# A change to a kernel

A Trainium2 kernel in Tile. Each change is traced through the code before it is run; then its result is given, and at the end why.

## The inputs

From the reference program:

~~~python
D_MODEL = 1024
BATCH = 1
SEQ = 256
DEPTH = 2
CHUNK = 64
D_FF = 2816
MIX_W = 256
N_BRANCH = 4
S5_GROUPS = 16
S5_GROUP_CH = MIX_W // S5_GROUPS
S5_STATE = 64
POOL_WINDOWS = (2, 4, 8, 16)
POOL_GROUP_CH = MIX_W // len(POOL_WINDOWS)
RW_HEAD = 64
RW_HEADS = MIX_W // RW_HEAD
RW_W_RANK = 64
RW_A_RANK = 64
RW_G_RANK = 128
RW_GN_EPS = 64e-5
CONV_W = 3
NORM_EPS = 1e-6
SPLIT_POINTS = tuple(MIX_W * i for i in range(1, 9))
IN_WIDTH = 8 * MIX_W + N_BRANCH * D_MODEL
kernel_name = 'hybrid_gated_s5_pool_rwkv7_shortconv_macaron'
~~~

The reference program's inputs, by name, type and shape:

~~~text
x: float32 [1, 256, 1024]
ffn1_norm: float32 [2, 1024]
ffn1_w_gate: float32 [2, 1024, 2816]
ffn1_w_up: float32 [2, 1024, 2816]
ffn1_w_down: float32 [2, 2816, 1024]
mix_norm: float32 [2, 1024]
w_in: float32 [2, 1024, 6144]
s5_lambda_re: float32 [2, 16, 64]
s5_lambda_im: float32 [2, 16, 64]
s5_log_dt: float32 [2, 16]
s5_b_re: float32 [2, 16, 64, 16]
s5_b_im: float32 [2, 16, 64, 16]
s5_c_re: float32 [2, 16, 16, 64]
s5_c_im: float32 [2, 16, 16, 64]
s5_d: float32 [2, 256]
s5_w_glu: float32 [2, 256, 256]
pool_w: float32 [2, 4, 64, 64]
pool_scale: float32 [2, 256]
rwkv_mu_rkv: float32 [2, 3, 256]
rwkv_mu_wag: float32 [2, 3, 1024]
rwkv_w0: float32 [2, 256]
rwkv_w1: float32 [2, 1024, 64]
rwkv_w2: float32 [2, 64, 256]
rwkv_a0: float32 [2, 256]
rwkv_a1: float32 [2, 1024, 64]
rwkv_a2: float32 [2, 64, 256]
rwkv_g1: float32 [2, 1024, 128]
rwkv_g2: float32 [2, 128, 256]
rwkv_k_k: float32 [2, 256]
rwkv_k_a: float32 [2, 256]
rwkv_r_k: float32 [2, 4, 64]
rwkv_ln_w: float32 [2, 256]
rwkv_ln_b: float32 [2, 256]
conv_w: float32 [2, 3, 256]
w_branch: float32 [2, 4, 256, 1024]
w_out: float32 [2, 1024, 1024]
ffn2_norm: float32 [2, 1024]
ffn2_w_gate: float32 [2, 1024, 2816]
ffn2_w_up: float32 [2, 1024, 2816]
ffn2_w_down: float32 [2, 2816, 1024]
final_norm: float32 [1024]
~~~

## The kernel

This version passes the check below. Parts that the changes do not touch are left out, as marked.

~~~python
import math
from contextlib import ExitStack
import concourse.bass as bass
import concourse.tile as tile
from concourse import mybir
from concourse._compat import with_exitstack
F32 = mybir.dt.float32
F32R = mybir.dt.float32r
BF16 = mybir.dt.bfloat16
AF = mybir.ActivationFunctionType
ALU = mybir.AluOpType
PSUM = bass.MemoryType.PSUM
DRAM = bass.MemoryType.DRAM
D = 1024
F = 2816
S = 256
L = 2
MW = 256
G = 16
GC = 16
ST = 64
C = 64
NCH = S // C
EM05 = math.exp(-0.5)
MAGIC = 12582912.0
CONST_COLS = {}
def _const_layout():
    off = 0
    for name, n in (("ident", 128), ("mask", 128), ("blkones", 128), ("blk2", 2), ("id64", 64),
                    ("lvl", 6 * 64), ("invc", 32), ("winv", 2), ("sgn", 1)):
        CONST_COLS[name] = (off, n)
        off += n
    return off
NCONST = _const_layout()
NRAW = 5
NWP = 4
NE = 22
NF = 4
NB = 4
NG = 4
def wA(n=1):
    return ("A", n, 0)
def wC(n=1):
    return ("C", n, 0)
def wB(n=0, banks=0):
    return ("B", n, banks)
def wT(n=1):
    return ("T", n, 0)
def wM(n=1, banks=0):
    return ("M", n, banks)
class Flow:
    def __init__(self, nwp):
        self.steps = []
        self.units = []
        self.threads = []
        self.nwp = nwp
        self.now = -1
        self.ticks = 0
        self.banks = NB
        self.hold = 2
    def step(self, fn, units=(), work=True):
        for u in units:
            if u not in self.units:
                self.units.append(u)
            u.last = len(self.steps)
        self.steps.append((fn, tuple(units), work))
    def spawn(self, gen):
        self.threads.append([None, gen])
        self._advance(self.threads[-1])
    def _advance(self, th):
        try:
            ph, n, banks = next(th[1])
        except StopIteration:
            self.threads.remove(th)
            return
        th[0] = (ph, (self.ticks if ph in "TM" else self.now) + n, banks)
    def _run(self, phase):
        again = True
        while again:
            again = False
            for th in list(self.threads):
# ... lines 82 to 84 left out
                if ph == phase and at <= (self.ticks if ph in "TM" else self.now) and banks <= self.banks:
                    self._advance(th)
                    if ph == "M":
                        return
                    again = True
    def tick(self):
        self.ticks += 1
        self._run("T")
        self._run("M")
    def _finish(self, n):
        while self.nfin < n:
            self.units[self.nfin].finish()
            self.nfin += 1
    def _convert(self):
        self._finish(self.nconv)
        while True:
            while self.nload < min(len(self.units), self.nfin + NRAW) and self.units[self.nload].can_load():
                self.units[self.nload].load()
# ... lines 103 to 134 left out
def trunk_kernel(ctx: ExitStack, tc: tile.TileContext, a, out, dbg=None):
    nc = tc.nc
    ve, sc, gp, pe = nc.vector, nc.scalar, nc.gpsimd, nc.tensor
    sp = nc.sync
    per = ctx.enter_context(tc.tile_pool(name="per", bufs=1))
    raw = ctx.enter_context(tc.tile_pool(name="raw", bufs=NRAW))
    wp = ctx.enter_context(tc.tile_pool(name="wp", bufs=NWP))
    scr = ctx.enter_context(tc.tile_pool(name="scr", bufs=1))
    small = ctx.enter_context(tc.tile_pool(name="small", bufs=2))
    dram = ctx.enter_context(tc.tile_pool(name="dram", bufs=1, space=DRAM))
    pa = ctx.enter_context(tc.tile_pool(name="pa", bufs=4, space=PSUM))
    pp = ctx.enter_context(tc.tile_pool(name="pp", bufs=NB, space=PSUM))
# ... lines 147 to 149 left out
    cst = per.tile([128, NCONST], F32, name="cst")
    x = [per.tile([128, D], F32, name=f"x{t}") for t in range(2)]
    def cc(name):
        o, n = CONST_COLS[name]
        return cst[:, o:o + n]
    ident = cc("ident")
    sgn = cc("sgn")
    cmin = per.tile([128, 8], F32, name="cmin")
    xh = per.tile([128, 8, S], F32R, name="xh")
    xl = per.tile([128, 8, S], F32R, name="xl")
    def xs(tl, t):
        return tl[:, :, t * 128:(t + 1) * 128]
    def bank(name="pb"):
        assert fl.banks > 0
        fl.banks -= 1
        return pp.tile([128, 512], F32, name=name, tag="pb")
    def free(n=1):
        fl.banks += n
        assert fl.banks <= NB
    def acc():
        return pa.tile([128, 512], F32, name="acc", tag="acc")
    def split(dh, dl, src, eng=ve):
        sc.activation(dh, src, AF.Copy)
        eng.tensor_tensor(out=dl, in0=src, in1=dh.bitcast(F32), op=ALU.subtract)
    def tt(o, i0, i1, op=ALU.mult, eng=ve):
        eng.tensor_tensor(out=o, in0=i0, in1=i1, op=op)
    def block(pool, nk, n, dt, name):
        return pool.tile([128, 1024], dt, name=name, tag=name)[:, :nk * n].rearrange("p (k f) -> p k f", k=nk)
    class Unit:
        def __init__(self, W, k0, nk, c0, n, eng=ve):
            self.spec = (W, k0, nk, c0, n)
            self.k0, self.nk, self.eng = k0, nk, eng
        def can_load(self):
            return True
        def load(self):
            W, k0, nk, c0, n = self.spec
            self.r = block(raw, nk, n, F32, "raw")
            sp.dma_start(out=self.r,
                         in_=W[k0 * 128:(k0 + nk) * 128, c0:c0 + n].rearrange("(k p) f -> p k f", p=128))
        def convert(self):
            W, k0, nk, c0, n = self.spec
            self.h = block(wp, nk, n, F32R, "wh")
            self.l = block(wp, nk, n, F32R, "wl")
            sc.activation(self.h, self.r, AF.Copy)
        def finish(self):
            tt(self.l, self.r, self.h.bitcast(F32), ALU.subtract, eng=self.eng)
    def mm3(ps, lh, ll, wh, wl, first, last):
        pe.matmul(ps, lhsT=lh, rhs=wh, start=first, stop=False)
        pe.matmul(ps, lhsT=lh, rhs=wl, start=False, stop=False)
        pe.matmul(ps, lhsT=ll, rhs=wh, start=False, stop=last)
    def mmu(ps, lh, ll, u, ktot):
        for k in range(u.nk):
            kk = u.k0 + k
            mm3(ps, lh(kk), ll(kk), u.h[:, k], u.l[:, k], kk == 0, kk == ktot - 1)
            fl.tick()
    def transposes(b, src, nb):
        for j in range(nb):
            pe.transpose(b[:, j * 128:(j + 1) * 128], src[:, j * 128:(j + 1) * 128], ident)
    def lxh(t):
        return lambda k: xh[:, k, t * 128:(t + 1) * 128]
    def lxl(t):
        return lambda k: xl[:, k, t * 128:(t + 1) * 128]
    rstd = {}
    def square_sum(t, hf, ss):
        junk = scr.tile([128, 512], BF16, name="junk", tag="junk")
        sc.activation(junk, x[t][:, hf * 512:(hf + 1) * 512], AF.Square, scale=1.0 / math.sqrt(D),
                      accum_out=ss[:, hf:hf + 1])
    def rsqrt_mean(t, ss):
        rs = small.tile([128, 1], F32, name=f"rs{t}", tag=f"rs{t}")
        gp.tensor_scalar(rs, ss[:, 0:1], ss[:, 1:2], 1e-6, op0=ALU.add, op1=ALU.add)
        gp.tensor_tensor(out=rs, in0=rs, in1=cmin[:, 0:1], op=ALU.pow)
        rstd[t] = rs
    def update(t, hf, p, scale):
        xx = x[t][:, hf * 512:(hf + 1) * 512]
        if scale == 1.0:
            tt(xx, p, xx, ALU.add)
        else:
            ve.scalar_tensor_tensor(out=xx, in0=p, scalar=scale, in1=xx, op0=ALU.mult, op1=ALU.add)
    def next_input(t, hf, p, scale, ss, gain):
# ... lines 229 to 235 left out
        xg = scr.tile([128, 4, 128], F32, name="xg", tag="xg", bufs=2)
# ... lines 237 to 249 left out
    def last_norm(t, hf, p, scale, ss):
# ... lines 251 to 253 left out
        if not hf:
            update(t, hf, p, scale)
            square_sum(t, hf, ss)
            pre = fin["pre"][t] = small.tile([128, 1], F32, name=f"pre{t}", tag=f"pre{t}")
# ... lines 258 to 260 left out
        s2 = small.tile([128, 2], F32, name=f"s2{t}", tag=f"s2{t}")
        for e in range(2):
            cs = slice(e * 256, e * 256 + 256)
            ve.scalar_tensor_tensor(out=xx[1][:, cs], in0=p[:, cs], scalar=scale, in1=xx[1][:, cs], op0=ALU.mult, op1=ALU.add)
            junk = scr.tile([128, 512], BF16, name="junk", tag="junk")
            sc.activation(junk[:, cs], xx[1][:, cs], AF.Square, scale=1.0 / math.sqrt(D), accum_out=s2[:, e:e + 1])
        rs = small.tile([128, 1], F32, name=f"rs{t}", tag=f"rs{t}")
        gp.tensor_scalar(rs, s2[:, 0:1], s2[:, 1:2], fin["pre"][t], op0=ALU.add, op1=ALU.add)
        gp.tensor_tensor(out=rs, in0=rs, in1=cmin[:, 0:1], op=ALU.pow)
        for h in range(2):
            xn = fin["pool"].tile([128, 512], F32, name="xn", tag="xn", bufs=4)
# ... lines 272 to 276 left out
    def later(n, gen):
        yield wA(n)
        yield from gen
    def down(W, nk, lh, ll, scale, gain):
        P = {}
        ss = {}
        def go(t, hf, u):
            def f():
                if (t, hf) not in P:
                    P[t, hf] = acc()
                    if t not in ss:
                        ss[t] = small.tile([128, 2], F32, name=f"ss{t}", tag=f"ss{t}")
                mmu(P[t, hf], lh(t), ll(t), u, nk)
                if u.k0 + u.nk == nk:
                    args = (t, hf, P[t, hf], scale, ss[t])
                    spawn(next_input(*args, gain) if gain else last_norm(*args))
            fl.step(f, [u])
        pooled = (1, 3, (0, 0), (2, 0)) if nk == 8 else ()
        def unit(i, k0, hf):
            return Unit(W, k0, 2, hf * 512, 512, gp if i in pooled else ve)
# ... lines 297 to 310 left out
    def ffn(l, which, final=False, extra=None, first=None):
        Wg, Wu, Wd = (a[f"ffn{which}_w_{n}"][l] for n in ("gate", "up", "down"))
        st = {}
        es = ExitStack()
        def enter():
            fp = es.enter_context(tc.tile_pool(name=f"ffn{l}{which}", bufs=1))
            st["fp"] = fp
            st["hh"] = [fp.tile([128, F // 128, 128], F32R, name=f"hh{t}") for t in range(2)]
            st["hl"] = [fp.tile([128, F // 128, 128], F32R, name=f"hl{t}") for t in range(2)]
            if final:
                fin["pool"] = fp
                fin["pre"] = {}
                fin["gb"] = fp.tile([128, D], F32, name="gb")
# ... lines 324 to 332 left out
        def act(t, pg, n, sl):
            yield wA(1)
            sg = st["fp"].tile([128, 512], F32, name="sg", tag="sg", bufs=2)
            sc.activation(sg[:, :n], pg[:, :n], AF.Silu, scale=rstd[t])
            sl[t] = sg
        def hid(t, pu, c0, n, sl):
            yield wA(1)
            sg = sl[t]
            hd = st["fp"].tile([128, 512], F32, name="hd", tag="hd", bufs=2)
# ... lines 342 to 354 left out
            def go(w, t, u, P=P, sl=sl, c0=c0, n=n):
                def f():
                    if (w, t) not in P:
                        P[w, t] = acc()
                    mmu(P[w, t][:, :n], lxh(t), lxl(t), u, 8)
                    if u.k0 + u.nk == 8:
                        spawn(act(t, P[w, t], n, sl) if w == 0 else hid(t, P[w, t], c0, n, sl))
                fl.step(f, [u])
# ... lines 363 to 377 left out
    vec = per.tile([128, 156], F32, name="vec")
# ... lines 379 to 414 left out
    def col(l, name, i=0):
        r, n = vrow[name]
        return vec[:, r + l * n + i:r + l * n + i + 1]
    LG = L * G
    s5t = {}
    def s5_discretise(tp):
        keep = ("ar", "ai", "cfr", "cfs", "m8", "c8", "s8")
        room = []
        for nm_, n_ in (("vb", 16), ("vt", 18), ("ca", 18)):
            big = tp.tile([128, n_, LG], F32, name="d_" + nm_, tag=nm_)
            room += [big[:, i] for i in range(n_)]
        def T(nm):
            if nm in keep:
                return per.tile([128, LG], F32, name="s5_" + nm, tag="s5_" + nm)
            return room.pop()
        lam = tp.tile([64, 2, ST], F32, name="lam")
# ... lines 431 to 434 left out
        gp.dma_start(out=ldt, in_=a["s5_log_dt"].rearrange("l g -> (l g)").partition_broadcast(128))
# ... lines 436 to 458 left out
        def mul(o, p_, q_):
            tt(o, p_, q_)
            return o
# ... lines 462 to 473 left out
        ve.tensor_scalar(r, r, 0.25, None, op0=ALU.mult)
# ... lines 475 to 479 left out
        ve.scalar_tensor_tensor(out=s, in0=s, scalar=1.0, in1=r, op0=ALU.add, op1=ALU.mult)
# ... lines 481 to 484 left out
        ve.tensor_scalar(c, c, 1.0, None, op0=ALU.add)
        t1 = T("t1")
        def double(s_, c_):
            mul(t1, s_, s_)
            ve.scalar_tensor_tensor(out=s_, in0=s_, scalar=2.0, in1=c_, op0=ALU.mult, op1=ALU.mult)
            ve.tensor_scalar(c_, t1, -2.0, 1.0, op0=ALU.mult, op1=ALU.add)
        for _ in range(2):
# ... lines 492 to 494 left out
        den, inv = T("den"), T("inv")
# ... lines 496 to 502 left out
        ve.scalar_tensor_tensor(out=pi, in0=li, scalar=-1.0, in1=inv, op0=ALU.mult, op1=ALU.mult)
# ... lines 504 to 518 left out
        for _ in range(3):
            double(s8, c8)
        s5t.update(ar=ar, ai=ai, cfr=cfr, cfs=cfs, m8=m8, c8=c8, s8=s8)
    def s5_prepare(l, tp):
# ... lines 523 to 527 left out
        LS = per.tile([128, G, 128], F32, name="LS", tag="LS")
        CA = per.tile([128, G, GC, 8], F32, name="CA", tag="CA")
        LK = per.tile([128, G, GC, 8], F32, name="LK", tag="LK")
        TC = per.tile([128, G, 32], F32, name="TC", tag="TC")
        TS = per.tile([128, G, 32], F32, name="TS", tag="TS")
        R8 = per.tile([128, G, 32], F32, name="R8", tag="R8")
        s5t[l] = dict(LS=LS, CA=CA, LK=LK, TC=TC, TS=TS, R8=R8)
        def tp_(o, i0, i1, op=ALU.mult):
            gp.tensor_tensor(out=o, in0=i0, in1=i1, op=op)
        Bb = tp.tile([128, 2, G, GC], F32, name="Bb", tag="Bb")
        for half, nm in ((0, "re"), (1, "im")):
# ... lines 539 to 541 left out
        Cr = tp.tile([128, 2, 3, ST], F32, name="Cr", tag="LKt")
        for k_, nm in ((0, "re"), (1, "im"), (2, "re")):
            sp.dma_start(out=Cr[:, :, k_], in_=a[f"s5_c_{nm}"][l].rearrange("(a g) h p -> (g h) a p", a=2))
        pw = tp.tile([128, 4, G, 9], F32, name="pw", tag="pw")
        tmp = tp.tile([128, 2, G, 16], F32, name="pwt", tag="pwt")
        PR, PI, PIS, PIN = (pw[:, i] for i in range(4))
# ... lines 548 to 551 left out
        def cmul_into(dr, di, n, br, bi, er, ei):
            sh = [128, G, n]
            e_r, e_i = er.to_broadcast(sh), ei.to_broadcast(sh)
            t1, t2 = tmp[:, 0, :, :n], tmp[:, 1, :, :n]
            tp_(t1, bi, e_i)
            tp_(t2, br, e_i)
            tp_(dr, br, e_r)
            tp_(di, bi, e_r)
            tp_(dr, dr, t1, ALU.subtract)
            tp_(di, di, t2, ALU.add)
# ... lines 562 to 578 left out
        gp.tensor_scalar(TS, TS, sgn, None, op0=ALU.mult)
        gp.tensor_copy(R8, s5t["m8"][:, gs].unsqueeze(2).to_broadcast([128, G, 32]))
        gp.memset(R8[:, :, 0:1], 0.0)
        BB = tp.tile([128, 2, G, GC], F32, name="BB", tag="BB")
        bt = tp.tile([128, G, GC], F32, name="bt", tag="kp")
# ... lines 584 to 592 left out
        X = tp.tile([128, 2, G, GC], F32, name="X", tag="X")
# ... lines 594 to 604 left out
        for q in range(4):
            qs = slice(4 * q, 4 * q + 4)
            q2 = slice(4 * (q % 2), 4 * (q % 2) + 4)
            if q % 2 == 0:
                kp = tp.tile([16, 8, 128], F32, name="kp", tag="kp")
                LKt = tp.tile([128, 8, 8, GC], F32, name="LKt", tag="LKt")
                gp.memset(LKt, 0.0)
            vb = tp.tile([128, 4, GC, 8], F32, name="vb", tag="vb")
            vt = tp.tile([128, 4, GC, 9], F32, name="vt", tag="vt")
            ca = tp.tile([128, 4, GC, 9], F32, name="ca", tag="ca")
# ... lines 615 to 617 left out
                def pwr(t_):
                    return t_[:, g, 7::-1].unsqueeze(1).to_broadcast(s3)
                def bb(i):
                    return BB[:, i, g].unsqueeze(2).to_broadcast(s3)
# ... lines 622 to 655 left out
    def mixer(l):
        es_ = ExitStack()
        st = {}
        def et(shape, nm, dt=F32):
            return st["mp"].tile(shape, dt, name=nm, tag="e", bufs=NE)
        def ft(shape, nm):
            return st["mp"].tile(shape, F32, name=nm, tag="f", bufs=NF)
        def e2(nm):
            return et([128, 2, S], nm)
        def enter():
            st["mp"] = es_.enter_context(tc.tile_pool(name=f"mix{l}", bufs=1))
            spawn(rwkv())
            spawn(conv())
            spawn(s5())
            spawn(pool())
# ... lines 671 to 673 left out
        def tm_evac(P, t, ev):
            ev[t] = et([128, 512], "tm")
            sc.activation(ev[t], P[t], AF.Copy, scale=rstd[t])
        def to_channels(ev, q, name):
            b = bank(name).rearrange("p (j t) -> p j t", j=2)
            for t in range(2):
                for j in range(2):
                    pe.transpose(b[:, j, t * 128:(t + 1) * 128], ev[t][:, (2 * q + j) * 128:(2 * q + j + 1) * 128], ident)
            got[name] = b
        def cols(names, mk):
            P = {}
            ev = {}
            def tm(t):
                yield wA(1)
                tm_evac(P, t, ev)
                if t == 0:
                    return
                for q in range(2):
                    yield wM(4 - 2 * q, 1)
                    to_channels(ev, q, names[q])
            def go(t, u):
                def f():
                    if t not in P:
                        P[t] = acc()
                    mmu(P[t], lxh(t), lxl(t), u, 8)
                    if u.k0 == 6:
                        spawn(tm(t))
                fl.step(f, [u])
            for k0 in range(0, 8, 2):
                u = mk(k0)
                for t in range(2):
                    go(t, u)
        def win(c0):
            return lambda k0: Unit(Win, k0, 2, c0, 512)
        class LowRank:
            nk = 2
            def __init__(self, k0):
                self.k0 = k0
            def can_load(self):
                return l in mu1
            def load(self):
                k0 = self.k0
                r = self.r = block(raw, 2, 512, F32, "raw")
                cols_ = ((0, 64), (64, 64), (128, 128))
                for nm, (c0, n) in zip(("w1", "a1", "g1"), cols_):
                    sp.dma_start(out=r[:, :, c0:c0 + n],
                                 in_=a[f"rwkv_{nm}"][l][k0 * 128:(k0 + 2) * 128].rearrange("(k p) f -> p k f", p=128))
                for i, (c0, n) in enumerate(cols_):
                    m_ = mu1[l][:, 8 * i + k0:8 * i + k0 + 2]
                    tt(r[:, :, 256 + c0:256 + c0 + n], r[:, :, c0:c0 + n],
                       m_.unsqueeze(2).to_broadcast([128, 2, n]), eng=gp)
            def convert(self):
                self.h = block(wp, 2, 512, F32R, "wh")
                self.l = block(wp, 2, 512, F32R, "wl")
                sc.activation(self.h, self.r, AF.Copy)
            def finish(self):
                tt(self.l, self.r, self.h.bitcast(F32), ALU.subtract)
        def until(name):
            while name not in got:
                yield wA(1)
        Y = {}
        def ysplit(b, src):
            h, lo = et([128, 2, S], f"yh{b}", F32R), et([128, 2, S], f"yl{b}", F32R)
            split(h, lo, src)
            Y[b] = (h, lo)
        def dump(nm, src):
            if dbg is not None and l == 0:
                sp.dma_start(out=dbg[nm].rearrange("(j p) t -> p j t", p=128), in_=src)
        def rwkv():
            yield wA(1)
            om = small.tile([128, 6], F32, name="om")
            r0, _ = vrow["rwkv_mu_rkv"]
            gp.tensor_scalar(om, vec[:, r0 + 6 * l:r0 + 6 * l + 6], -1.0, 1.0, op0=ALU.mult, op1=ALU.add)
            lw = et([128, 2, MW], "lw")
            sp.dma_start(out=lw[0:64, 0], in_=a["rwkv_w2"][l])
            sp.dma_start(out=lw[64:128, 0], in_=a["rwkv_a2"][l])
            sp.dma_start(out=lw[:, 1], in_=a["rwkv_g2"][l])
            def tshift(ps, i, nm):
                z = e2(nm)
                for j in range(2):
                    sc.activation(z[:, j], ps[:, j], AF.Copy, scale=om[:, 2 * i + j:2 * i + j + 1])
                for j in range(2):
                    ve.scalar_tensor_tensor(out=z[:, j, 1:], in0=ps[:, j, :S - 1],
                                            scalar=col(l, "rwkv_mu_rkv", 2 * i + j),
                                            in1=z[:, j, 1:], op0=ALU.mult, op1=ALU.add)
                return z
            yield from until("zA")
            yield wA(1)
            z = e2("z")
            sc.activation(z, got["zA"], AF.Copy)
            free()
            yield from until("zB")
            yield wA(1)
            tt(z, z, got["zB"], ALU.subtract)
# ... lines 768 to 771 left out
            sc.activation(z[:, 1], z[:, 1], AF.Sigmoid)
            scm = et([128, 8 * C], "scm")
            gp.memset(scm, 1.0)
            gp.memset(scm[:, 0::C], 0.0)
            sig, aa, gg = e2("sig"), e2("aa"), e2("gg")
            rows = (slice(0, 64), slice(64, 128), slice(0, 128))
            for i, (o_, nm) in enumerate(((sig, "rwkv_w0"), (aa, "rwkv_a0"), (gg, None))):
                yield wM(2 if i else 6, 1)
                p = bank("lr").rearrange("p (j t) -> p j t", j=2)
                for j in range(2):
                    pe.matmul(p[:, j], lhsT=lw[rows[i], i // 2, j * 128:(j + 1) * 128], rhs=z[rows[i], i // 2],
                              start=True, stop=True)
                yield wA(1)
                if nm:
                    for j in range(2):
                        sc.activation(o_[:, j], p[:, j], AF.Sigmoid, bias=col(l, nm, j))
                else:
                    sc.activation(o_, p, AF.Copy)
                free()
            yield from until("r")
            yield wA(1)
            r_ = tshift(got["r"], 0, "r")
# ... lines 794 to 798 left out
            for j in range(2):
                sc.activation(kk[:, j], k_[:, j], AF.Copy, scale=col(l, "rwkv_k_k", j))
            sc.activation(sq, kk, AF.Square)
            yield wM(8, 1)
            sp_ = bank("ssq")
            for t in range(2):
                for j in range(2):
                    o = (2 * t + j) * 2
                    pe.matmul(sp_[:, o:o + 2], lhsT=sq[:, j, t * 128:(t + 1) * 128], rhs=cc("blk2"),
                              start=True, stop=True)
            yield wA(1)
            rn = small.tile([128, 8], F32, name="rn")
# ... lines 811 to 813 left out
            yield wA(3)
            rx = et([128, 8, 64], "rx")
            ve.tensor_copy(rx, rn.unsqueeze(2).to_broadcast([128, 8, 64]))
            yield wM(12, 1)
            nb = bank("nb").rearrange("p (j t) -> p j t", j=2)
            for t in range(2):
                for j in range(2):
                    o = (2 * t + j) * 2
                    pe.matmul(nb[:, j, t * 128:(t + 1) * 128], lhsT=rx[:, o:o + 2].rearrange("p h s -> p (h s)"),
                              rhs=ident, start=True, stop=True)
            yield wA(1)
            tt(kk, nb, kk)
            free()
            yield from until("v")
            yield wA(1)
            v_ = tshift(got["v"], 2, "v")
# ... lines 830 to 837 left out
            yield wA(1)
            tt(L1[:, 1], L0[:, 0, :, C - 1:C].to_broadcast([128, 8, C]), L0[:, 0], ALU.subtract)
            yield wA(1)
            sc.activation(L1[:, 0], L0[:, 0], AF.Exp, scale=EM05)
# ... lines 842 to 846 left out
                ve.tensor_scalar(kp[:, j], aa[:, j], -1.0, col(l, "rwkv_k_a", j), op0=ALU.add, op1=ALU.mult)
            ve.scalar_tensor_tensor(out=kp, in0=kp, scalar=1.0, in1=k_, op0=ALU.add, op1=ALU.mult)
            ve.scalar_tensor_tensor(out=bvec, in0=kk, scalar=-1.0, in1=aa, op0=ALU.mult, op1=ALU.mult)
            yield wA(1)
            DG = et([128, 8, C], "DG")
            id8 = cc("id64").unsqueeze(1).to_broadcast([128, 8, C])
            tt(DG, id8, Pt[:, :, C - 1:C].to_broadcast([128, 8, C]), eng=gp)
            rk = e2("rk")
            for j in range(2):
                ve.scalar_tensor_tensor(out=rk[:, j], in0=r_[:, j], scalar=col(l, "rwkv_r_k", j), in1=kp[:, j],
                                        op0=ALU.mult, op1=ALU.mult)
            W = st["mp"].tile([128, 4, 6, C], F32, name="W")
            KB2 = ft([128, 4, 4, C], "KB2")
            BK = ft([128, 4, 4, C], "BK")
            def me(t_):
                return t_.rearrange("p j (m e t) -> p (j m) e t", m=2, e=2)
            def mf(t_):
                return t_.rearrange("p (q e) t -> p q e t", e=2)
            tt(W[:, :, 0::4], me(kk), mf(Pm))
            yield wA(1)
            tt(BK[:, :, 0::3], me(bvec), mf(iP))
            tt(W[:, :, 2::3], me(r_), mf(Pt))
            yield wA(1)
            tt(BK[:, :, 1:3], me(kp), mf(iP))
            gp.tensor_copy(W[:, :, 1::2][:, :, 0:2], me(v_))
            tt(KB2[:, :, 0::3], me(bvec), mf(PC), eng=gp)
            tt(KB2[:, :, 1:3], me(kp), mf(PC), eng=gp)
            Gm = []
            maskb = cc("mask").unsqueeze(1).to_broadcast([128, 4, 128])
            for h in range(4):
                yield wM(4 if h == 0 else 2, 1)
                j, e = h // 2, h % 2
                es = slice(64 * e, 64 * e + 64)
                p = bank("gm").rearrange("p (c t) -> p c t", c=4)
                for c in range(4):
                    m, o = c // 2, c % 2
                    lhs = BK[es, 2 * j + m, 2 * o:2 * o + 2].rearrange("p k t -> p (k t)")
                    rhs = W[es, 2 * j + m, 0:3:2] if o == 0 else W[es, 2 * j + m, 4:6]
                    pe.matmul(p[:, c], lhsT=lhs, rhs=rhs, start=True, stop=True)
                yield wA(1)
                g_ = et([128, 4, 128], f"Gm{h}")
                tt(g_, p, maskb)
                free()
                Gm.append(g_)
            Gb = [g_.rearrange("p (m o) s -> p o m s", o=2) for g_ in Gm]
            Tm = et([128, 8, C], "Tm")
            Rm = et([128, 8, C], "Rm")
            def lvl(i):
                Bl = et([128, 4, 2, C], "Bl")
                mk = cc("lvl")[:, i * 64:(i + 1) * 64].unsqueeze(1)
                for o in range(2):
                    ps_ = slice(64 * o, 64 * o + 64)
                    for h in range(4):
                        tt(Bl[ps_, h], Gb[h][ps_, o, :, 0:64], mk[ps_].to_broadcast([64, 2, C]), eng=gp)
                return Bl.rearrange("p h m s -> p (h m) s")
            def pair_mm(p, lhs, rhs):
                p = p.rearrange("p (u s) -> p u s", u=8)
                for u in range(8):
                    if u == 4:
                        yield wM()
                    for o in range(2):
                        ps_ = slice(64 * o, 64 * o + 64)
                        pe.matmul(p[ps_, u], lhsT=lhs[ps_, u], rhs=rhs[ps_, u], start=True, stop=True)
                return p
            B0 = lvl(0)
            Bl = lvl(1)
            tt(Rm, B0, id8, ALU.add, eng=gp)
            UV = ft([128, 4, 4, C], "UV")
            RH = ft([128, 4, 2, 2, C], "RH")
            BKt = ft([128, 2, 4, 128], "BKt")
            UVv = UV.rearrange("p h (m o) s -> p o h m s", o=2)
            for j in range(2):
                yield wM(2 if j else 6, 2)
                p = bank("tmA").rearrange("p (c s) -> p c s", c=4)
                p2 = bank("tmB").rearrange("p (c s) -> p c s", c=4)
                for c in range(4):
                    m, o = c // 2, c % 2
                    pe.transpose(p[:, c], W[:, 2 * j + m, 3 * o:3 * o + 2].rearrange("p k t -> p (k t)"), ident)
                    pe.transpose(p2[:, c], KB2[:, 2 * j + m, 2 * o:2 * o + 2].rearrange("p k t -> p (k t)"), ident)
                yield wA(1)
                pr_ = p.rearrange("p (m o) (e s) -> p o e m s", o=2, e=2)
                hs = slice(2 * j, 2 * j + 2)
                ve.tensor_copy(RH[0:64, hs, :, 0], pr_[0:64, 0])
                ve.tensor_copy(RH[64:128, hs, :, 0], pr_[64:128, 1])
                sc.activation(UVv[64:128, 0, hs], pr_[64:128, 0], AF.Copy)
                sc.activation(UVv[0:64, 1, hs], pr_[0:64, 1], AF.Copy)
                yield wA(1)
                sc.activation(BKt[:, j], p2, AF.Copy)
                free(2)
            yield wM(8, 2)
            p, pk_ = bank("inv"), bank("akv").rearrange("p (h m s) -> p h m s", h=4, m=2)
            p = yield from pair_mm(p, B0, id8)
            for h in range(4):
                if h % 2 == 0:
                    yield wM()
                for c in range(4):
                    m, o = c // 2, c % 2
                    kr = slice(64 - 64 * o, 128 - 64 * o)
                    br = slice(64 * o, 64 * o + 64)
                    pe.matmul(pk_[br, h, m], lhsT=Gm[h][kr, c, 0:64], rhs=UV[kr, h, c], start=True, stop=True)
            yield wA(1)
            tt(Tm, p, id8, ALU.add)
            free()
            sc.activation(RH[:, :, :, 1], pk_, AF.Copy)
            free()
            for i in range(1, 6):
                yield wM(2, 1)
                p = yield from pair_mm(bank("inv"), Bl, Tm)
                yield wT()
                Xm = et([128, 8, C], "Xm")
                sc.activation(Xm, p, AF.Copy)
                free()
                if i < 5:
                    Bl = lvl(i + 1)
                yield wM(2, 2)
                p2 = bank("inv")
                if i < 5:
                    p3 = yield from pair_mm(bank("inv"), Rm, Xm)
                    yield wM()
                p2 = yield from pair_mm(p2, Xm, Rm)
                if i < 5:
                    tt(Tm, p3, Tm, ALU.add)
                    free()
                yield wT()
                tt(Rm, p2, Rm, ALU.add)
                free()
            W1 = et([128, 4, 2, C], "W1")
            for hp in range(2):
                yield wM(4 - 2 * hp, 1)
                p = bank("wu").rearrange("p (h m k s) -> p h m k s", h=2, m=2, k=2)
                for h2 in range(2):
                    h = 2 * hp + h2
                    if h2:
                        yield wM()
                    for m in range(2):
                        for o in range(2):
                            br = slice(64 * o, 64 * o + 64)
                            pe.matmul(p[br, h2, m], lhsT=Rm[br, 2 * h + m], rhs=RH[br, h, m], start=True, stop=True)
                yield wA(1)
                hs = slice(2 * hp, 2 * hp + 2)
                ve.tensor_copy(W1[:, hs], p[:, :, :, 0])
                for o in range(2):
                    br = slice(64 * o, 64 * o + 64)
                    sc.activation(UVv[br, o, hs], p[br, :, :, 1], AF.Copy)
                free()
            QT = et([128, 4, 2, C], "QT")
            MT = et([128, 8, C], "MT")
            MTv = MT.rearrange("p (q o) s -> p o q s", o=2)
            DGv = DG.rearrange("p (q o) s -> p o q s", o=2)
            Nz = et([128, 3, 2, C], "Nz")
            for o in range(2):
                yield wM(4 - 2 * o, 1)
                br = slice(64 * o, 64 * o + 64)
                p = bank("mq").rearrange("p (k q s) -> p k q s", k=2, q=4)
                for j in range(2):
                    if j:
                        yield wM()
                    for m in range(2):
                        for e in range(2):
                            h, c = 2 * j + e, 2 * m + o
                            es = slice(64 * e, 64 * e + 64)
                            pe.matmul(p[es, 0, 2 * j + m], lhsT=W1[br, h, m], rhs=BKt[br, j, c, es], start=True, stop=True)
                            pe.matmul(p[es, 1, 2 * j + m], lhsT=W1[br, h, m], rhs=Gm[h][br, c, 64:128], start=True, stop=True)
                yield wA(1)
                tt(MTv[:, o], p[:, 0], DGv[:, o], ALU.add)
# ... lines 1012 to 1016 left out
            for c in range(3):
                if c:
                    yield wM()
                for h in range(4):
                    j, e = h // 2, h % 2
                    es = slice(64 * e, 64 * e + 64)
                    pe.matmul(pn[es, c, j], lhsT=BKt[:, j, c, es], rhs=UV[:, h, c], start=True, stop=True)
            for c in range(4):
                m, o = c // 2, c % 2
                br = slice(64 * o, 64 * o + 64)
                if c % 2 == 0:
                    yield wM()
                for h in range(4):
                    pe.matmul(po[br, m, h], lhsT=Gm[h][:, c, 64:128], rhs=UV[:, h, c], start=True, stop=True)
            yield wA(1)
            sc.activation(Nz, pn[:, 0:3], AF.Copy)
            free()
            on = et([128, 2, 4, C], "on")
            sc.activation(on, po, AF.Copy)
            free()
            Z = [Nz[:, 0]]
            for c in range(1, 3):
                yield wM(2 if c > 1 else 4, 1)
                p = bank("zc").rearrange("p (j s) -> p j s", s=C)
                for h in range(4):
                    j, e = h // 2, h % 2
                    es = slice(64 * e, 64 * e + 64)
                    pe.matmul(p[es, j], lhsT=MT[es, 4 * j + c], rhs=Z[-1][es, j], start=True, stop=True)
                yield wA(1)
                tt(Nz[:, c], p[:, 0:2], Nz[:, c], ALU.add)
# ... lines 1047 to 1052 left out
            for e in range(2):
                es = slice(64 * e, 64 * e + 64)
                pz_ = pzb[e].rearrange("p (m j s) -> p m j s", m=4, j=2)
                if e:
                    yield wM()
                for c in range(1, 4):
                    m, o = c // 2, c % 2
                    br = slice(64 * o, 64 * o + 64)
                    for j in range(2):
                        pe.matmul(pz_[br, m, j], lhsT=QT[es, 2 * j + m, o], rhs=Z[c - 1][es, j], start=True, stop=True)
                pz.append(pz_)
            pe.matmul(pb_, lhsT=cc("blkones"), rhs=rk, start=True, stop=True)
            yield wA(1)
            for e in range(2):
# ... lines 1067 to 1073 left out
            st6 = small.tile([128, 8, 6], F32, name="st6")
            mv = small.tile([128, 8, 2], F32, name="mv")
# ... lines 1076 to 1081 left out
            rs = small.tile([128, 8], F32, name="grs")
            gp.tensor_scalar(rs, mv[:, :, 1], 64e-5, None, op0=ALU.add)
            gp.tensor_tensor(out=rs, in0=rs, in1=cmin, op=ALU.pow)
            tt(o8, o8, mv[:, :, 0:1].to_broadcast([128, 8, C]), ALU.subtract)
            yield wA(2)
            tt(o8, o8, rs.unsqueeze(2).to_broadcast([128, 8, C]))
            yield wM(8, 1)
            pt_ = bank("oT").rearrange("p (j t) -> p j t", j=2)
# ... lines 1090 to 1104 left out
        def s5():
            yield from until("ua")
            yield wA(1)
            pu = got["ua"]
            t5 = s5t[l]
            us = et([128, 2, 8, 32], "us")
            sc.activation(us, pu.rearrange("p j (b i) -> p j i b", i=8), AF.Copy)
            free()
            ud = dram.tile([G, GC, 8, 32], F32, name=f"ud{l}")
            nc.scalar.dma_start(out=ud.rearrange("(j g) h i b -> (g h) j (i b)", j=2), in_=us.rearrange("p j i b -> p j (i b)"))
            glu = et([128, 2, MW], "glu")
            sp.dma_start(out=glu, in_=a["s5_w_glu"][l].rearrange("(k p) f -> p k f", p=128))
            yield wA(3)
            U8 = et([128, G, 32], "U8")
            sp.dma_start(out=U8, in_=ud.rearrange("g h i b -> (h i) g b"))
            yield wM(14, 1)
            sT = bank("sT").rearrange("p (u s) -> p u s", u=4)
            for u in range(4):
                if u == 2:
                    yield wM()
                for q in range(4):
                    g = 4 * q + u
                    pe.matmul(sT[32 * q:32 * q + 32, u], lhsT=U8[:, g], rhs=t5["LS"][:, g], start=True, stop=True)
            yield wA(1)
            sN, sW = et([128, 4, 128], "sN"), et([128, 4, 128], "sW")
            sc.activation(sN, sT, AF.Copy)
            ve.tensor_copy(sW[:, :, 0:64], sT[:, :, 64:128])
            ve.tensor_copy(sW[:, :, 64:128], sT[:, :, 0:64])
# ... lines 1133 to 1140 left out
            yield wA(1)
            gA, gB, gt = et([128, G, 32], "gA"), et([128, G, 32], "gB"), et([128, G, 32], "gt")
            TC, TS = t5["TC"], t5["TS"]
            tt(gA, sS, TC)
# ... lines 1145 to 1152 left out
            f_ = lambda t_: t_.rearrange("p g b -> p (g b)")
            for g_ in (gA, gB):
                yield wA(1)
                ve.tensor_tensor_scan(out=f_(g_), data0=f_(t5["R8"]), data1=f_(g_), initial=0.0,
# ... lines 1157 to 1220 left out
        def pool():
            yield from until("ub")
            yield wA(1)
            ub = e2("ub")
            sc.activation(ub, got["ub"], AF.Copy)
            free()
            pw_ = et([128, 2, 128], "poolw")
            gp.memset(pw_, 0.0)
            yield wA(1)
# ... lines 1230 to 1233 left out
            prev = ub
            ic = cc("invc").rearrange("p (j t) -> p j t", j=2)
            wi = cc("winv")
            for i, sft in enumerate((1, 2, 4, 8)):
                cur = e2("ws")
                j, e = i // 2, i % 2
                jj = slice(0 if i < 2 else 1, 2)
                es = slice(64 * e, 64 * e + 64)
                gp.tensor_copy(cur[:, jj, :sft], prev[:, jj, :sft])
                gp.tensor_tensor(out=cur[:, jj, sft:], in0=prev[:, jj, sft:], in1=prev[:, jj, :S - sft], op=ALU.add)
                gp.tensor_tensor(out=pl[es, j, :16], in0=cur[es, j, :16], in1=ic[es, j], op=ALU.mult)
                gp.tensor_scalar(pl[es, j, 16:], cur[es, j, 16:], wi[es, j:j + 1], None, op0=ALU.mult)
                prev = cur
            tt(pl, pl, ub, ALU.subtract, eng=gp)
            yield wM(22, 1)
            pp_ = bank("pool").rearrange("p (j t) -> p j t", j=2)
            for j in range(2):
                pe.matmul(pp_[:, j], lhsT=pw_[:, j], rhs=pl[:, j], start=True, stop=True)
            yield wA(1)
            yb = e2("yb")
            for j in range(2):
                sc.activation(yb[:, j], pp_[:, j], AF.Copy, scale=col(l, "pool_scale", j))
            free()
            yield wA(1)
            ysplit(1, yb)
            dump("yb", yb)
        def conv():
            yield from until("z_in")
            yield wA(1)
            zin = e2("zin")
            sc.activation(zin, got["z_in"], AF.Copy)
            free()
            yield from until("bg")
            yield wA(1)
            bg = e2("bg")
            sc.activation(bg, got["bg"], AF.Copy)
            free()
            yield from until("cg")
            yield wA(1)
            zc = e2("zc")
# ... lines 1274 to 1277 left out
            for j in range(2):
                sc.activation(cv[:, j], zc[:, j], AF.Copy, scale=col(l, "conv_w", 4 + j))
                for w in (1, 0):
                    ve.scalar_tensor_tensor(out=cv[:, j, 2 - w:], in0=zc[:, j, :S - 2 + w],
# ... lines 1282 to 1290 left out
        def gate_steps(b):
            for hf in range(2):
                P = {}
                def ev(t, hf, P):
                    yield wA(1)
                    g_ = st["mp"].tile([128, 512], F32, name="gate", tag="gate", bufs=NG)
                    sc.activation(g_, P[t], AF.Sigmoid, scale=rstd[t])
                    gts[b, t, hf] = g_
                for k0 in range(0, 8, 2):
                    u = Unit(Win, k0, 2, 2048 + b * D + hf * 512, 512)
                    for t in range(2):
                        def f(t=t, u=u, hf=hf, P=P):
                            if t not in P:
                                P[t] = acc()
                            mmu(P[t], lxh(t), lxl(t), u, 8)
                            if u.k0 == 6:
                                spawn(ev(t, hf, P))
                        fl.step(f, [u])
        def merge(b, t, hf, p, first, lastb):
            yield wA(1)
            g_ = gts.pop((b, t, hf))
            if first:
                mg[t, hf] = st["mp"].tile([128, 512], F32, name=f"mg{t}{hf}", tag=f"mg{t}{hf}")
                tt(mg[t, hf], p, g_)
                return
            m_ = mg[t, hf]
            tt(g_, p, g_)
            if not lastb:
                tt(m_, m_, g_, ALU.add, eng=gp)
                return
            tt(m_, m_, g_, ALU.add)
            yield wM(4, 1)
            p = bank()
# ... lines 1324 to 1327 left out
        def branch_steps(b, first=False, lastb=False):
            for hf in range(2):
                u = Unit(a["w_branch"][l, b], 0, 2, hf * 512, 512)
                for t in range(2):
                    def f(t=t, hf=hf, u=u):
                        assert b in Y, (l, b)
                        yh, yl = Y[b]
                        ts_ = slice(t * 128, (t + 1) * 128)
                        p = acc()
                        mmu(p, lambda k: yh[:, k, ts_], lambda k: yl[:, k, ts_], u, 2)
                        spawn(merge(b, t, hf, p, first, lastb))
                    fl.step(f, [u])
# ... lines 1340 to 1344 left out
        gate_steps(3)
        branch_steps(3, first=True)
        gate_steps(1)
        branch_steps(1)
        gate_steps(0)
        branch_steps(0)
        gate_steps(2)
        branch_steps(2, lastb=True)
        down(a["w_out"][l], 8, lxh, lxl, 1.0, ("ffn2_norm", l))
        fl.step(es_.close, work=False)
# ... lines 1355 to 1358 left out
    def start(fp):
        vr = fp.tile([128, 3, 128], F32, name="vr")
        for i, (f_, n) in enumerate(((0, 0), (9, 8), (12, 8))):
            spawn(load_vecs(i, vr, f_, n))
        sp.dma_start(out=x[1], in_=a["x"][0, 128:256])
        spawn(rest())
        for t in range(2):
            ss = small.tile([128, 2], F32, name=f"ss{t}", tag=f"ss{t}")
            for hf in range(2):
                spawn(later(1 + t + 3 * hf, next_input(t, hf, None, 1.0, ss, ("ffn1_norm", 0))))
    def rest():
        yield wA(5)
        nc.scalar.dma_start(out=cst[:, i_n:], in_=a["const"][:, i_n:])
    for l in range(L):
        ffn(l, 1, extra=lambda fp, l=l: s5_prepare(l, fp), first=None if l else start)
        mixer(l)
        ffn(l, 2, final=l + 1 == L)
    fl.run()
    fin["close"]()
_INS = ['x', 'ffn1_norm', 'ffn1_w_gate', 'ffn1_w_up', 'ffn1_w_down', 'mix_norm', 'w_in',
        's5_lambda_re', 's5_lambda_im', 's5_log_dt', 's5_b_re', 's5_b_im', 's5_c_re', 's5_c_im',
        's5_d', 's5_w_glu', 'pool_w', 'pool_scale', 'rwkv_mu_rkv', 'rwkv_mu_wag', 'rwkv_w0',
        'rwkv_w1', 'rwkv_w2', 'rwkv_a0', 'rwkv_a1', 'rwkv_a2', 'rwkv_g1', 'rwkv_g2', 'rwkv_k_k',
        'rwkv_k_a', 'rwkv_r_k', 'rwkv_ln_w', 'rwkv_ln_b', 'conv_w', 'w_branch', 'w_out',
        'ffn2_norm', 'ffn2_w_gate', 'ffn2_w_up', 'ffn2_w_down', 'final_norm']
_OUTS = [((1, S, D), 'float32')]
def _constants():
    import numpy as np
    c = np.zeros((128, NCONST), np.float32)
    def put(name, v):
        o, n = CONST_COLS[name]
        c[:, o:o + n] = np.asarray(v, np.float32).reshape(128, n)
    p = np.arange(128)
    q = np.arange(64)
    put("ident", np.eye(128))
    s = p[:, None] % 64
    t = p[None, :] % 64
    put("mask", np.where(p[None, :] < 64, s < t, s <= t))
    put("blkones", p[:, None] // 64 == p[None, :] // 64)
    put("blk2", p[:, None] // 64 == np.arange(2)[None, :])
    put("id64", s == q[None, :])
    lv = []
    for i in range(6):
        n = 1 << i
        a_, b_ = s // n, q[None, :] // n
        lv.append((a_ // 2 == b_ // 2) & (a_ % 2 == 0) & (b_ % 2 == 1))
    put("lvl", np.concatenate(lv, 1))
    ic = np.zeros((128, 2, 16))
    wi = np.zeros((128, 2))
    tt = np.arange(1, 17)
    for i, w in enumerate((2, 4, 8, 16)):
        ic[64 * (i % 2):64 * (i % 2) + 64, i // 2] = 1.0 / np.minimum(tt, w)
        wi[64 * (i % 2):64 * (i % 2) + 64, i // 2] = 1.0 / w
    put("invc", ic)
    put("winv", wi)
    put("sgn", np.where(p < 64, 1.0, -1.0))
    return c
def kernel(**inputs):
    import numpy as _np
    import concourse.bacc as _bacc
    import concourse.tile as _tile
    from concourse import mybir as _mybir
    from concourse.bass_utils import run_bass_kernel_spmd as _run
    nc = _bacc.Bacc("TRN2", target_bir_lowering=False, num_devices=1)
    arrays, args = {}, {}
    for name in _INS + ["const"]:
        v = _constants() if name == "const" else _np.ascontiguousarray(inputs[name])
        arrays[f"in_{name}_dram"] = v
        args[name] = nc.dram_tensor(f"in_{name}_dram", v.shape, _mybir.dt.from_np(v.dtype), kind="ExternalInput").ap()
    shape, dtype = _OUTS[0]
    o = nc.dram_tensor("out_0_dram", shape, _mybir.dt.from_np(_np.dtype(dtype)), kind="ExternalOutput").ap()
    with _tile.TileContext(nc) as tc:
# ... lines 1431 to 1434 left out
~~~

## The check

Each version is built for the chip and then run in the instruction-level simulator with its race detector on. The run must end, and the outputs must be finite and agree with the reference within bounds. A version can fail by a data race, a semaphore race, a deadlock, NaN or inf, wrong values, a read of memory that it has not written, or a refusal by the build. The simulator fills memory that was never written with NaN and refuses most reads of bytes that still belong to an earlier tile. Tile gives a tile its slot at its first write; tiles of one tag take their slots in the order in which the code first writes them, while other ready work may be reordered; a deadlock over slots is found when the kernel is built.

## Change 1, to the kernel above

~~~diff
--- before.py
+++ after.py
@@ -27,14 +27,14 @@
 def _const_layout():
     off = 0
     for name, n in (("ident", 128), ("mask", 128), ("blkones", 128), ("blk2", 2), ("id64", 64),
-                    ("lvl", 6 * 64), ("invc", 32), ("winv", 2), ("sgn", 1)):
+                    ("id32", 32), ("lvl", 5 * 32), ("invc", 32), ("winv", 2), ("sgn", 1)):
         CONST_COLS[name] = (off, n)
         off += n
     return off
 NCONST = _const_layout()
 NRAW = 5
 NWP = 4
-NE = 22
+NE = 20
 NF = 4
 NB = 4
 NG = 4
@@ -871,7 +871,10 @@
             gp.tensor_copy(W[:, :, 1::2][:, :, 0:2], me(v_))
             tt(KB2[:, :, 0::3], me(bvec), mf(PC), eng=gp)
             tt(KB2[:, :, 1:3], me(kp), mf(PC), eng=gp)
+            def small_tile(nm):
+                return st["mp"].tile([128, 8, 32], F32, name=nm, tag="q", bufs=7)
             Gm = []
+            dg = small_tile("dg")
             maskb = cc("mask").unsqueeze(1).to_broadcast([128, 4, 128])
             for h in range(4):
                 yield wM(4 if h == 0 else 2, 1)
@@ -888,29 +891,28 @@
                 tt(g_, p, maskb)
                 free()
                 Gm.append(g_)
-            Gb = [g_.rearrange("p (m o) s -> p o m s", o=2) for g_ in Gm]
-            Tm = et([128, 8, C], "Tm")
-            Rm = et([128, 8, C], "Rm")
+                gv = g_.rearrange("p (m o) s -> p o m s", o=2)
+                for q in range(4):
+                    qs, cs = slice(32 * q, 32 * q + 32), slice(32 * (q % 2), 32 * (q % 2) + 32)
+                    gp.tensor_copy(dg[qs, 2 * h:2 * h + 2], gv[qs, q // 2, :, cs])
+            quarters = [(slice(32 * q, 32 * q + 32), q // 2, slice(32 * (q % 2), 32 * (q % 2) + 32)) for q in range(4)]
+            id32 = cc("id32").unsqueeze(1).to_broadcast([128, 8, 32])
             def lvl(i):
-                Bl = et([128, 4, 2, C], "Bl")
-                mk = cc("lvl")[:, i * 64:(i + 1) * 64].unsqueeze(1)
-                for o in range(2):
-                    ps_ = slice(64 * o, 64 * o + 64)
-                    for h in range(4):
-                        tt(Bl[ps_, h], Gb[h][ps_, o, :, 0:64], mk[ps_].to_broadcast([64, 2, C]), eng=gp)
-                return Bl.rearrange("p h m s -> p (h m) s")
-            def pair_mm(p, lhs, rhs):
-                p = p.rearrange("p (u s) -> p u s", u=8)
+                Bl = small_tile("Bl")
+                tt(Bl, dg, cc("lvl")[:, 32 * i:32 * i + 32].unsqueeze(1).to_broadcast([128, 8, 32]), eng=gp)
+                return Bl
+            def quad_mm(p, lhs, rhs):
                 for u in range(8):
                     if u == 4:
                         yield wM()
-                    for o in range(2):
-                        ps_ = slice(64 * o, 64 * o + 64)
-                        pe.matmul(p[ps_, u], lhsT=lhs[ps_, u], rhs=rhs[ps_, u], start=True, stop=True)
-                return p
+                    for qs, _, _ in quarters:
+                        pe.matmul(p[qs, u], lhsT=lhs[qs, u], rhs=rhs[qs, u], start=True, stop=True)
+            def inv_bank():
+                return bank("inv")[:, 0:256].rearrange("p (u s) -> p u s", u=8)
+            Tm, Rd = small_tile("Tm"), small_tile("Rd")
             B0 = lvl(0)
             Bl = lvl(1)
-            tt(Rm, B0, id8, ALU.add, eng=gp)
+            tt(Rd, B0, id32, ALU.add, eng=gp)
             UV = ft([128, 4, 4, C], "UV")
             RH = ft([128, 4, 2, 2, C], "RH")
             BKt = ft([128, 2, 4, 128], "BKt")
@@ -934,8 +936,8 @@
                 sc.activation(BKt[:, j], p2, AF.Copy)
                 free(2)
             yield wM(8, 2)
-            p, pk_ = bank("inv"), bank("akv").rearrange("p (h m s) -> p h m s", h=4, m=2)
-            p = yield from pair_mm(p, B0, id8)
+            p, pk_ = inv_bank(), bank("akv").rearrange("p (h m s) -> p h m s", h=4, m=2)
+            yield from quad_mm(p, B0, id32)
             for h in range(4):
                 if h % 2 == 0:
                     yield wM()
@@ -945,31 +947,59 @@
                     br = slice(64 * o, 64 * o + 64)
                     pe.matmul(pk_[br, h, m], lhsT=Gm[h][kr, c, 0:64], rhs=UV[kr, h, c], start=True, stop=True)
             yield wA(1)
-            tt(Tm, p, id8, ALU.add)
+            tt(Tm, p, id32, ALU.add)
             free()
             sc.activation(RH[:, :, :, 1], pk_, AF.Copy)
             free()
-            for i in range(1, 6):
+            for i in range(1, 5):
                 yield wM(2, 1)
-                p = yield from pair_mm(bank("inv"), Bl, Tm)
+                p = inv_bank()
+                yield from quad_mm(p, Bl, Tm)
                 yield wT()
-                Xm = et([128, 8, C], "Xm")
+                Xm = small_tile("Xm")
                 sc.activation(Xm, p, AF.Copy)
                 free()
-                if i < 5:
+                if i < 4:
                     Bl = lvl(i + 1)
                 yield wM(2, 2)
-                p2 = bank("inv")
-                if i < 5:
-                    p3 = yield from pair_mm(bank("inv"), Rm, Xm)
-                    yield wM()
-                p2 = yield from pair_mm(p2, Xm, Rm)
-                if i < 5:
-                    tt(Tm, p3, Tm, ALU.add)
-                    free()
+                p3, p2 = inv_bank(), inv_bank()
+                yield from quad_mm(p3, Rd, Xm)
+                yield wM()
+                yield from quad_mm(p2, Xm, Rd)
+                tt(Tm, p3, Tm, ALU.add)
+                free()
                 yield wT()
-                tt(Rm, p2, Rm, ALU.add)
+                tt(Rd, p2, Rd, ALU.add)
                 free()
+            Rm = et([128, 8, C], "Rm")
+            for qs, _, cs in quarters:
+                gp.tensor_copy(Rm[qs, :, cs], Rd[qs])
+            for o in range(2):
+                gp.memset(Rm[64 * o + 32:64 * o + 64, :, 0:32], 0.0)
+            yield wM(2, 1)
+            p = inv_bank()
+            for u in range(8):
+                h, m = u // 2, u % 2
+                for o in range(2):
+                    lo, hi = slice(64 * o, 64 * o + 32), slice(64 * o + 32, 64 * o + 64)
+                    pe.matmul(p[hi, u], lhsT=Gm[h][lo, 2 * m + o, 32:64], rhs=Tm[lo, u], start=True, stop=True)
+            yield wT()
+            Xm = small_tile("Xm")
+            for o in range(2):
+                hi = slice(64 * o + 32, 64 * o + 64)
+                sc.activation(Xm[hi], p[hi], AF.Copy)
+            free()
+            yield wM(2, 1)
+            p = inv_bank()
+            for u in range(8):
+                for o in range(2):
+                    lo, hi = slice(64 * o, 64 * o + 32), slice(64 * o + 32, 64 * o + 64)
+                    pe.matmul(p[lo, u], lhsT=Xm[hi, u], rhs=Rd[hi, u], start=True, stop=True)
+            yield wT()
+            for o in range(2):
+                lo = slice(64 * o, 64 * o + 32)
+                ve.tensor_copy(Rm[lo, :, 32:64], p[lo])
+            free()
             W1 = et([128, 4, 2, C], "W1")
             for hp in range(2):
                 yield wM(4 - 2 * hp, 1)
@@ -1397,10 +1427,12 @@
     put("blkones", p[:, None] // 64 == p[None, :] // 64)
     put("blk2", p[:, None] // 64 == np.arange(2)[None, :])
     put("id64", s == q[None, :])
+    r = np.arange(32)
+    put("id32", p[:, None] % 32 == r[None, :])
     lv = []
-    for i in range(6):
+    for i in range(5):
         n = 1 << i
-        a_, b_ = s // n, q[None, :] // n
+        a_, b_ = p[:, None] % 32 // n, r[None, :] // n
         lv.append((a_ // 2 == b_ // 2) & (a_ % 2 == 0) & (b_ % 2 == 1))
     put("lvl", np.concatenate(lv, 1))
     ic = np.zeros((128, 2, 16))
~~~

### Trace

1. The diff by hunk.
   - Layout: `id32` (32 columns) is added and `lvl` shrinks from 384 to 160 columns. `NE` goes from 22 to 20.
   - `rwkv`: new tag "q" with 7 buffers of [128, 8, 32]. `dg` is filled by GpSimd inside the Gm loop.
   - `Gb`, `pair_mm` and 64-wide `lvl` are replaced by `quarters`, `id32`, 32-wide `lvl`, `quad_mm` and `inv_bank`. `Tm`/`Rd` move to tag "q".
   - The level loop runs i = 1..4, always updating `Tm`. `Rm` (tag "e") is then assembled, with two matmul rounds for the off-diagonal block.
   - `_constants`: `id32` and five levels on p % 32.

2. Constants. NCONST was 128+128+128+2+64+384+32+2+1 = 869; it is now 128+128+128+2+64+32+160+32+2+1 = 677. `put("lvl", ...)` joins five arrays [128, 32] = 160 columns, which fits the reshape. `p[:, None] % 32 // n` parses as (p % 32) // n. The new name `r` overwrites nothing used in the printed remainder; `s` and `q` stay intact for the mask and `id64`.

3. Does `dg` take the right blocks? `gv` is `p o m s` with c = 2m+o. For q=0: partitions 0:32, o=0, columns 0:32. For q=1: partitions 32:64, o=0, columns 32:64. For q=3: partitions 96:128, o=1, columns 32:64. Each is a diagonal 32-block of the 64x64 part that the old `lvl` read, and it goes to `dg[qs, 2h:2h+2]`, so u = 2h+m. Shapes are [32, 2, 32] on both sides. Over h=0..3 and q=0..3 every byte of `dg` is written before `lvl(0)` reads it. GpSimd touches only SBUF here. Its quadrant copies are followed by GpSimd reads; Tile puts in the dependency.

4. The recurrence. `Rd = I + B0`, and the first product is B0ᵀ·I, so `Tm = I + B0ᵀ = Rdᵀ`. At i=1, Xm = Blᵀ·Tm, p3 = Rdᵀ·Xm and p2 = Xmᵀ·Rd = R·B·R. Both products are issued before either update. At i=4, `lvl(4)` was made at i=3 and has n=16, which completes 32. `lvl(5)` is never asked for, since `if i < 4` guards it. `Tm` must be current after i=4 for the new tail; the unconditional `tt(Tm, p3, Tm, ALU.add)` supplies that.

5. The tail. First round: lhsT = `Gm[h][lo, 2m+o, 32:64]`, rhs = `Tm[lo, u]`, giving Bᵀ·R_loᵀ on `hi`. The mask s < t is all ones for lo rows and hi columns, so B is whole. Second round: `Xm[hi]`ᵀ·`Rd[hi]` = R_lo·B·R_hi on `lo`. That is the upper-right block of the 64-inverse. The sign agrees with R += R·B·R.

6. Is any byte unwritten? `p[hi]` is written for u=0..7, all 256 columns, and only `p[hi]` is read. `Xm[lo]` is never written in the last Xm, but only `Xm[hi]` is read. `Rm`: for o=0, lo rows get 0:32 from q=0 and 32:64 from VectorE; hi rows get 0:32 from the memset and 32:64 from q=1. For o=1 the same holds at 64..127. `Rm` is complete before `lhsT=Rm[br, 2 * h + m]`.

7. Are the TensorE operands legal, and can two row tiles meet in one quadrant? `quad_mm` uses row tile 32q and column tile 32q. The Trainium skill (TensorE: Matmul & The Clock Gate) allows operand starts at 0/32/64/96 for row and column tiles. In the tail row tile 0 writes quadrant 1 and 64 writes 3, then row tile 32 writes quadrant 0 and 96 writes 2, each round in its own bank tile. The PSUM page makes the collision of different row tiles a matter of one bank and quadrant. For u=0, 4 and 7 each quadrant sees a single row tile. Every matmul has start=True and uses its own columns with nothing accumulating, so cleared bits spoil no sum. Between tiles sharing a bank slot the evacuation read stands.

8. Slots of "q". First writes in order: dg, B0, Bl1, Rd, Tm, Xm1, Bl2: seven. The eighth, Xm2, needs a free slot; B0 has been read by the Rd add and the first `quad_mm`, both before it, and Bl1 by round 1. Middle trip i=3: live are dg, Rd, Tm, Bl3, Xm3, Bl4 = 6. Last: Rd, Tm, Xm4. Slots come from a free pool, so long-lived `dg` does not block reuse.

9. Bank counts. `wM(8, 2)` is followed by two banks and two frees. Per level: one bank, one free; two banks, two frees. Tail: one and one, twice. `fl.banks` returns to its value, and the p3 and p2 tiles are first written in the order they are taken. The number of yields in the tail does not exceed the removed i=5 round with its inner waits, so the assertion `b in Y` is not pushed later.

10. Does tag "e" at 20 deadlock? During the inversion the old code held Tm, Rm, two Bl and Xm: five slots. The new code holds none there and one `Rm` afterwards. Before Gm, rwkv holds about eight (gg, r_, kk, v_, kp, bvec, DG, rk). After, it uses about twelve, not all held at once: four Gm, Rm, W1, QT, MT, Nz, DG, gg, rk. The old inversion phase, at Gm x4, DG, gg, rk plus five, was as high or higher, and the other threads add to either. A drop of two is plausible, but the exact interleaving depends on `_run` and `conv`, partly left out. No cycle is visible.

11. Space. Change: -2·2048 for "e", +7·1024 for "q", -768 for constants = +2304 B. Visible sum in the mixer: per 59584, raw 20480, wp 32768, scr 5120, small about 1216, e 40960, f 16384, W 6144, q 7168, gate 8192, mg 8192: 206208 B. The Trainium skill (SBUF) gives about 208 KiB, leaving about 6600 B for unseen tiles. The printed names suggest only small ones.

12. Leftover names: `pair_mm` and `Gb` have no printed use left, and `id8` still serves `DG`. The reused `p`, `h`, `m`, `u` are reassigned before the W1 uses.

13. Weighing. No printed line fails. The remaining risks are slot pressure on "e" and space. The riskiest new access is the read of `Rm` assembled from three writers; `ve.tensor_copy(Rm[lo, :, 32:64], p[lo])` completes it under Tile's tracking. The forecast is a pass.

Verdict before the run: it passes the check (chance of passing: 80 in 100).

### Result

The version passed the check.

## Why change 1 passed

A near version deadlocked:

~~~text
DeadlockException: Deadlock detected!
Tile cv_2792 (needed by I-2793, InstActivation from kernel.py::1309) is waiting for a slot of tag 'e' of pool 'mix0' (bufs=22); all of that tag's slots are held by Bl_2784, Bl_2786, DG_2604, Gm0_2701, Gm1_2729, Gm2_2754, Gm3_2776, Hs_2736, Rd_2783, U8_2456, bg_2707, dg_2660, gA_2636, gB_2637, gg_2195, glu_2395, rk_2606, us_2391, v_2534, yh1_2683, yl1_2684, zc_2760.
Tile raw_2812 (needed by I-2813, InstDMACopy from kernel.py::187) is waiting for a slot of tag 'raw' (without tag= or offset=, a tile's tag is its name) of pool 'raw' (bufs=5); all of that tag's slots are held by raw_2565, raw_2616, raw_2667, raw_2711, raw_2763.
[cut]
~~~

From that version to this one:

~~~diff
--- before.py
+++ after.py
@@ -35,5 +35,5 @@
 NRAW = 5
 NWP = 4
-NE = 22
+NE = 20
 NF = 4
 NB = 4
@@ -872,6 +872,8 @@
             tt(KB2[:, :, 0::3], me(bvec), mf(PC), eng=gp)
             tt(KB2[:, :, 1:3], me(kp), mf(PC), eng=gp)
+            def small_tile(nm):
+                return st["mp"].tile([128, 8, 32], F32, name=nm, tag="q", bufs=7)
             Gm = []
-            dg = et([128, 8, 32], "dg")
+            dg = small_tile("dg")
             maskb = cc("mask").unsqueeze(1).to_broadcast([128, 4, 128])
             for h in range(4):
@@ -896,6 +898,4 @@
             quarters = [(slice(32 * q, 32 * q + 32), q // 2, slice(32 * (q % 2), 32 * (q % 2) + 32)) for q in range(4)]
             id32 = cc("id32").unsqueeze(1).to_broadcast([128, 8, 32])
-            def small_tile(nm):
-                return et([128, 8, 32], nm)
             def lvl(i):
                 Bl = small_tile("Bl")
~~~

The change could most easily break on slots of tag "e". The near version took `dg` from it through `et([128, 8, 32], "dg")`, and `Rd`, `Tm`, `Xm` and every `Bl` through `et([128, 8, 32], nm)`. Its build stopped with `cv_2792` waiting while all 22 slots were held. Four of the holders are `dg_2660`, `Rd_2783`, `Bl_2784` and `Bl_2786`.

The line that keeps this version right is `return st["mp"].tile([128, 8, 32], F32, name=nm, tag="q", bufs=7)`, together with `dg = small_tile("dg")`. With those four in "q", the message's list leaves 18 holders in "e". `cv` makes 19, under `NE = 20`. That subtraction is an inference from the message; the pass agrees with it.

The kernel before the change likely fit because it had no `dg`. At that point it wrote only `B0`, `Bl` and `Rm`, so 18 + 3 + `cv` is exactly 22 (count at that point not run).

Tag "q" holds itself. The first seven writes are `dg`, `B0`, `Bl`, `Rd`, `Tm`, `Xm`, `Bl`, and by the eighth `B0` and the first `Bl` have had their last readers.

The deciding rule comes from the message and the check's statement: a tile's first write waits for a free slot of its tag, and a cycle of such waits is refused at build.

The trace in hindsight. The forecast was right. Step 10 faced the real risk but closed it with "A drop of two is plausible"; that was a guess resting on left-out lines.

Step 10 is false in "five slots": `Xm` is copied from the product that read the current `Bl`, so the old level loop needs four, `Tm`, `Rm`, `Xm` and the next `Bl`. That leaves the old phase at four `Gm`, `DG`, `gg`, `rk` and four more: eleven, beside the step's own twelve, which are never all held at once. Both of those lists also leave out `v_`, which the message shows still held (`v_2534`) beside the four `Gm`. Step 8 is false in "Rd, Tm, Bl3, Xm3, Bl4 = 6": `Bl3` is read before `Xm3` is written, so five with `dg`.

Step 13 names `Rm` as riskiest, but the near run points to `cv` and tag "e". The result settles the doubts on slots in step 10 and on space in step 11. Step 7's quadrant reasoning is untested on a chip.

To carry over. When a change adds a long-lived tile such as `dg` to a tag shared by interleaved threads, or cuts that tag's `bufs`, count the holders across all threads at each first write. Small tiles with a short local life can be counted alone only if they have their own tag.
